# A change to a kernel

A Trainium2 kernel in raw Bass. Each change is traced through the code before it is run; then its result is given, and at the end why.

## The inputs

From the reference program:

~~~python
D_MODEL = 1024
BATCH = 1
SEQ = 128
DEPTH = 1
DEC_BATCH = 1
DEC_SEQ = 512
PAST_LEN = 256
GRID_W = 64
D_MIX = D_MODEL
D_RWKV = D_MIX // 2
D_CONV = D_MIX - D_RWKV
HEAD_DIM = 64
N_RWKV_HEADS = D_RWKV // HEAD_DIM
CONV_WIDTH = 31
LORA_W = 64
LORA_A = 64
LORA_G = 128
N_GROUPS = 4
N_EXP_PER_GROUP = 8
N_EXPERTS = N_GROUPS * N_EXP_PER_GROUP
TOP_K = 2
D_EXPERT = 256
N_MOD = 6
RMS_EPS = 1e-6
LN_EPS = 1e-5
GN_EPS = 64e-5
SHIFT_COLS = 3 * D_RWKV + LORA_W + LORA_A
IN_COLS = SHIFT_COLS + LORA_G + 2 * D_CONV
kernel_name = 'hymba_rwkv7_conformer_hmoe_diffusion_step'
~~~

The reference program's inputs, by name, type and shape:

~~~text
x_prompt: float32 [1, 128, 1024]
x_sample: float32 [1, 512, 1024]
state_rwkv: float32 [1, 1, 2, 8, 64, 64]
c: float32 [1, 1024]
c_ctx: float32 [1024]
ada_w: float32 [1, 1024, 6144]
ada_b: float32 [1, 6144]
norm1_g: float32 [1, 1024]
w_in: float32 [1, 1024, 2816]
tshift_mu: float32 [1, 2, 1664]
decay_w0: float32 [1, 2, 512]
decay_lora_b: float32 [1, 2, 64, 512]
iclr_a0: float32 [1, 2, 512]
iclr_lora_b: float32 [1, 2, 64, 512]
key_k: float32 [1, 2, 512]
key_a: float32 [1, 2, 512]
bonus_r_k: float32 [1, 2, 8, 64]
gate_lora_b: float32 [1, 128, 512]
gn_g: float32 [1, 512]
gn_b: float32 [1, 512]
conv_dw_w: float32 [1, 31, 512]
conv_dw_b: float32 [1, 512]
conv_ln_g: float32 [1, 512]
conv_ln_b: float32 [1, 512]
w_out: float32 [1, 1024, 1024]
norm2_g: float32 [1, 1024]
router_group_w: float32 [1, 1024, 4]
router_group_b: float32 [1, 4]
router_expert_w: float32 [1, 1024, 32]
router_expert_b: float32 [1, 32]
expert_w_gate: float32 [1, 32, 1024, 256]
expert_w_up: float32 [1, 32, 1024, 256]
expert_w_down: float32 [1, 32, 256, 1024]
final_norm_g: float32 [1024]
~~~

## The kernel

This version passes the check below. Parts that the changes do not touch are left out, as marked.

~~~python
from contextlib import ExitStack
import concourse.bass as bass
from concourse import mybir
F32 = mybir.dt.float32
I32 = mybir.dt.int32
U32 = mybir.dt.uint32
ALU = mybir.AluOpType
ACT = mybir.ActivationFunctionType
AX_X = mybir.AxisListType.X
P = 128
D = 1024
KD = D // P
TP, TS = 128, 512
T = TP + TS
TILES = T // P
DR = 512
PAIRS = DR // P
# ... lines 18 to 23 left out
RMS_EPS, LN_EPS, GN_EPS = 1e-6, 1e-5, 64e-5
# ... lines 25 to 32 left out
PAR = {}
_at = 0
for _name, _n in PAR_ROWS:
    PAR[_name] = _at
    _at += _n
NPAR = _at
# ... lines 39 to 44 left out
FIXED_EXPERTS = (0, 8, 16)
# ... lines 46 to 59 left out
COFF = {}
# ... lines 61 to 64 left out
NCONST = _at
NKEEP = COFF["lane_row"]
class Chain:
    def __init__(self, eng, sem):
        self.eng, self.sem, self.n = eng, sem, 0
# ... lines 70 to 73 left out
    def announce(self, ins, sem, n):
        ins.then_inc(sem, 1)
        self.eng.wait_ge(sem, n)
def build(nc, ins, consts, pos, outs):
    ctx = ExitStack()
    with ctx:
        def sem(name):
            return ctx.enter_context(nc.semaphore(name))
# ... lines 82 to 84 left out
        arena = ctx.enter_context(nc.sbuf_tensor("arena", [P, ARENA], F32))
        psum = [ctx.enter_context(nc.psum_tensor(f"bank{i}", [P, 512], F32)) for i in range(8)]
# ... lines 87 to 99 left out
            def take(self, *shape):
                n = 1
                for s in shape:
                    n *= s
                off = self.at
                self.at += n
                assert self.at <= self.end, (self.at, self.end)
                return view(off, *shape)
        keep = Region(0)
        cst = keep.take(NKEEP)
        par = keep.take(NPAR)
# ... lines 111 to 115 left out
        def const(name):
            at, n = COFF[name], dict(CONSTS)[name]
            return cst[:, at:at + n] if at < NKEEP else late[:, at - NKEEP:at - NKEEP + n]
# ... lines 119 to 179 left out
        modrows = dram("modrows", [2, 6 * D])
# ... lines 181 to 189 left out
        d_self, a_self, g_self = sem("vector_step"), sem("scalar_step"), sem("pool_step")
# ... lines 191 to 220 left out
        def ada_load(m):
# ... lines 222 to 226 left out
            if m >= 4:
# ... lines 228 to 231 left out
                sp.dma_start(adab[0:2, m % 2],
                             ins["ada_b"][0:1, m * 512:(m + 1) * 512].broadcast_to([2, 512])).then_inc(s_adab[m % 2], 16)
# ... lines 234 to 236 left out
        def sp_front():
            sp = nc.sync
            sp.dma_start(cst, consts[:, 0:NKEEP]).then_inc(s_const, 16)
# ... lines 240 to 264 left out
        def z_taken_by_scalar(chain, n):
# ... lines 266 to 289 left out
            nc.scalar.activation(dst[:, ZS:ZS + HALF - TP], lo[:, TP:HALF], ACT.Copy).then_inc(s_zeva, 1)
        def act_front():
# ... lines 292 to 335 left out
            for part in range(2):
# ... lines 337 to 339 left out
                for k in (4 * part, 4 * part + 1):
                    for c, cols in enumerate((slice(0, P), slice(P, T))):
                        ins_ = nc.scalar.activation(hT[:, k, cols], hT[:, k, cols], ACT.Identity,
                                                    bias=modcol[:, 0, 2 * k + c:2 * k + c + 1],
                                                    scale=modcol[:, 1, 2 * k + c:2 * k + c + 1])
# ... lines 345 to 637 left out
        BANK = {use: bank for uses in USES.values() for use, bank in uses}
        FILLED, READ = {}, {}
# ... lines 640 to 668 left out
        def sp_mix():
            sp = nc.sync
            for ev, u, i in order("sp") + [("final", NU - 1, 0)]:
# ... lines 672 to 713 left out
                elif ev == "final":
# ... lines 715 to 719 left out
                    for c in range(2):
                        sp.dma_start(mrow[16 * c:16 * c + 16], modrows[c, 3 * D:5 * D].rearrange("(a p) -> a p", p=P)
                                     ).then_inc(s_rw, 16)
                    sp.dma_start(mrow[32:40], ins["norm2_g"][0].rearrange("(a p) -> a p", p=P)).then_inc(s_rw, 16)
                    sp.dma_start(rw_[:, :, 0:4], ins["router_group_w"][0].rearrange("(k p) n -> p k n", p=P)
                                 ).then_inc(s_rw, 16)
                    sp.dma_start(rw_[:, :, 4:36], ins["router_expert_w"][0].rearrange("(k p) n -> p k n", p=P)
                                 ).then_inc(s_rw, 16)
                    sp.dma_start(rb[:, 0:4], ins["router_group_b"].broadcast_to([P, 4])).then_inc(s_rw, 16)
                    sp.dma_start(rb[:, 4:36], ins["router_expert_b"].broadcast_to([P, 32])).then_inc(s_rw, 16)
# ... lines 730 to 739 left out
        def act_mix(chain, events):
            act = nc.scalar
            for ev, u, i in events:
# ... lines 743 to 748 left out
                if ev == "xl":
                    act.wait_ge(s_zeva, ZDONE[12])
                    act.wait_ge(s_zevd, ZDONE[12])
                    for d in range(2):
                        for n, (off, ln, at) in enumerate([(ZP, TP, 0), (ZS, TS, TP)]):
                            seg = (d, 0, off, ln, 0)
                            c = PAR["mu"] + 13 * d + 12
                            chain.announce(nc.scalar.activation(xlora[:, d, at:at + ln], previous(zlora, seg), ACT.Copy,
                                                                scale=par[:, c:c + 1]), s_xlA, 2 * d + n + 1)
# ... lines 758 to 793 left out
                elif ev == "square":
                    act.wait_ge(s_shiftD, 3 * u + 2)
                    for n, s in enumerate(segs):
                        ins_ = nc.scalar.activation(T0[:, s[4]:s[4] + s[3]], XK[:, s[4]:s[4] + s[3]], ACT.Square,
                                                    scale=pcol("kk", s[0], s[1]))
# ... lines 799 to 1094 left out
        def pe_mix(events):
            pe = nc.tensor
            for ev, u, i in events:
# ... lines 1098 to 1188 left out
                elif ev[:-1] in ("merge_y", "merge_z"):
                    wait_read(pe, u, "q0")
                    lo, hi = slice(0, 32), slice(32, 64)
                    for name in ({"merge_y": "y", "merge_z": "z"}[ev[:-1]],):
                        for h in (int(ev[-1]),):
# ... lines 1194 to 1198 left out
                            for n in range(16):
                                p_ = 16 * h + n
                                c = slice(32 * n, 32 * n + 32)
                                bank = psum[BANK[f"{name}{h}"]]
# ... lines 1203 to 1272 left out
        NB = 6
        ebuf = [ARENA - (n + 1) * EXPERT for n in range(NB)]
# ... lines 1275 to 1279 left out
        LAST_USE = {k: n for n, (_tile, _ranks) in enumerate(ROWS) for k in _ranks}
# ... lines 1281 to 1283 left out
        late = regp.take(NCONST - NKEEP)
        after_late = regp.at
        x2, sh2b = regp.take(TILES, D), regp.take(2, D)
        regs = Region(low, ebuf[2])
        conv = regs.take(4, CT)
        xtmp_at = regs.at
        sq_p, rstd_p = regs.take(PAIRS, TP), regs.take(PAIRS, TP)
        assert regs.at <= unit_at + 2 * GC * C + 2 * COLS
        xtmp, xsq = view(xtmp_at, D), regs.take(D)
        rega = Region(wbase, unit_at)
        sq_c, sq_y = rega.take(4, CT), rega.take(PAIRS, TS)
        rstd, rstd_y = rega.take(CT), rega.take(PAIRS, TS)
        g1b, gain2 = regs.take(2, D), regs.take(2, D)
        h2, sq_pos = regs.take(D), regs.take(D)
        rwg, lgc = regs.take(2, KD * 36), regs.take(2, 36)
        lg, sel, cand, top8, low4 = regs.take(36), regs.take(32), regs.take(32), regs.take(8), regs.take(4)
        xT = view(zbase + 3 * PAIRS * ZT + ZT, KD, P)
        regx = Region(zbase + 3 * PAIRS * ZT + 8 * C, zbase + 3 * PAIRS * ZT + ZT)
        mcol, lgrow, gcol = regx.take(40), regx.take(72), regx.take(2, KD)
        mrow = view(zbase + 3 * PAIRS * ZT + ZT + DR + T, P)
        regl = Region(keep.at - 2 * DR, keep.at)
        rw_, rb = regl.take(KD, 36), regl.take(36)
# ... lines 1306 to 1311 left out
        s_modb, s_conv_in = sem("mod_rows_landed"), sem("conv_landed")
        s_rw = sem("router_landed")
        s_gmean, s_gvar, s_gate = sem("head_means"), sem("head_variances"), sem("gates_summed")
        s_gd, s_gsq, s_gstd, s_gv, s_mixa = (sem(n) for n in (
# ... lines 1316 to 1322 left out
        s_rwsum, s_rwtaken = (sem(n) for n in ("router_parts_summed", "router_parts_taken"))
        HC = [(0, 328), (328, CT)]
        MCOL, LROW, LBC = 200, 240, 320
# ... lines 1326 to 1330 left out
        def sp_out():
            sp = nc.sync
            sp.wait_ge(s_gvar, 5)
# ... lines 1334 to 1336 left out
            for c in (1, 0):
                sp.dma_start(g1b[:, c], modrows[c:c + 1, 2 * D:3 * D].broadcast_to([P, D])).then_inc(s_x2in, 16)
            sp.wait_ge(s_cn, 4)
            for c in (1, 0):
                sp.dma_start(gain2[:, c], modrows[c:c + 1, 4 * D:5 * D].broadcast_to([P, D])).then_inc(s_modb, 16)
# ... lines 1342 to 1356 stand in the diff
            sp = nc.sync
            n = turn_of(i)
            b = ebuf[n % NB]
            if i < len(FIXED_EXPERTS):
                e = FIXED_EXPERTS[LOADS[i] - FIXED]
            else:
                e = sp.value_load(eid[0:1, LOADS[i]:LOADS[i] + 1].bitcast(I32), min_val=0, max_val=NEXP - 1)
            for m, name in enumerate(("expert_w_gate", "expert_w_up", "expert_w_down")):
                if n >= NB:
                    done = LAST_USE[LOADS[n - NB]] + 1
                    if m == 0:
                        sp.wait_ge(s_gu, done)
                    if m == 2:
                        sp.wait_ge(s_edown, done)
                landed = s_edw[n % NB] if m == 2 else s_egu[n % NB]
                sp.dma_start(view(b + 2048 * m, 2048), ins[name][0, bass.ds(e, 1)].rearrange(
                    "o (p c) f -> p (o c f)", p=P)).then_inc(landed, 16)
        def pe_out():
            pe = nc.tensor
            def y_mean(j):
                if j >= 2:
                    pe.wait_ge(s_gv, 2 + j - 2)
# ... lines 1379 to 1384 left out
            def y_var(j):
                pe.wait_ge(s_gsq, 4 + j + 1)
                nc.tensor.matmul(psum[2 + j % 2][:, :], headones, sq_y[:, j], start=True, stop=True).then_inc(s_gvar, 1)
            def y_gate(j):
                if j >= 2:
                    pe.wait_ge(s_mixa, j - 1)
                else:
                    pe.wait_ge(s_gateb, 32)
                    pe.wait_ge(s_gv, 1)
                nc.tensor.matmul(psum[j % 2][:, :], gateb[:, j * P:(j + 1) * P], gsig[:, TP:T],
                                 start=True, stop=True).then_inc(s_gate, 1)
            def router_rows(step):
                if step == 0:
                    pe.wait_ge(s_s0, 2)
                    pe.wait_ge(s_rw, 16 * 7)
                    nc.tensor.transpose(psum[6][:, MCOL:MCOL + 40], mrow[0:40, :], ident[0:40, 0:40]).then_inc(s_rwsum, 1)
                elif step == 1:
                    pe.wait_ge(s_rwtaken, 1)
# ... lines 1403 to 1407 left out
                    mm.then_inc(s_rwsum, 1)
                else:
                    pe.wait_ge(s_rwtaken, 2)
                    nc.tensor.matmul(psum[6][:, LBC:LBC + 72], ones[0:1, :], lgrow[0:1, :],
                                     start=True, stop=True).then_inc(s_rwsum, 1)
# ... lines 1413 to 1428 left out
            mm.then_inc(s_gvar, 1)
# ... lines 1430 to 1444 left out
            nc.tensor.matmul(psum[4][:, :], headones, ysum[:, :, 0:TP], start=True, stop=True).then_inc(s_gmean, 1)
# ... lines 1446 to 1449 left out
            mm.then_inc(s_gate, 1)
            router_rows(0)
            pe.wait_ge(s_wout, 16)
            def turn(q):
                i = WTILES[q]
                for h, taken in ((0, s_xTa), (1, s_xTd)):
# ... lines 1456 to 1458 left out
                    else:
                        pe.wait_ge(s_mixa, 5)
# ... lines 1461 to 1464 left out
            def logits(q):
                i = WTILES[q]
                if q == 0:
                    pe.wait_ge(s_rwtaken, 3)
# ... lines 1469 to 1477 left out
            for q, i in enumerate(WTILES):
                if i == 0:
                    pe.wait_ge(s_mixa, 5)
                for n in range(2):
                    if q >= 2:
                        pe.wait_ge(s_x2, 2 * (q - 2) + n + 1)
                    elif q == 1 and n == 0:
                        pe.wait_ge(s_mixa, 4)
                    for c in range(8):
                        if q == 0 and n == 0:
                            pe.wait_ge(s_mixa if c < 4 else s_mixc, c % 4 + 1)
# ... lines 1489 to 1494 left out
                    if q == 0 and n == 0:
                        pe.wait_ge(s_gsq, 9)
# ... lines 1497 to 1503 stand in the diff
                if 0 < q < TILES - 1:
# ... lines 1505 to 1508 left out
        def dve_out(chain):
            dve = nc.vector
            def y_centre(j, n):
                dve.wait_ge(s_gmean, n)
                chain.announce(nc.vector.scalar_tensor_tensor(ysum[:, j, TP:T], psum[2 + j % 2][:, :], -1.0 / 64,
                                                              ysum[:, j, TP:T], ALU.mult, ALU.add),
                               s_gd, j + 1 if j < 2 else 4 + j + 1)
            def y_variance(j):
                dve.wait_ge(s_gvar, j + 2)
                chain.announce(nc.vector.tensor_scalar(rstd_y[:, j], psum[2 + j % 2][:, :], 1.0 / 64, GN_EPS,
                                                       ALU.mult, ALU.add), s_gv, j + 2)
# ... lines 1520 to 1531 left out
            dve.wait_ge(s_gvar, 1)
# ... lines 1533 to 1538 left out
            def conv_normed(j):
                dve.wait_ge(s_gstd, 1)
                chain.announce(nc.vector.tensor_tensor(conv[:, j], conv[:, j], rstd, ALU.mult), s_cn, j + 1)
            def y_mixed(j):
                y = ysum[:, j, TP:T]
                g, b_ = PAR["gng"] + j, PAR["gnb"] + j
                dve.wait_ge(s_gstd, j + 2)
                chain(nc.vector.scalar_tensor_tensor(y, y, par[:, g:g + 1], rstd_y[:, j], ALU.mult, ALU.mult))
                dve.wait_ge(s_gate, j + 1)
# ... lines 1548 to 1561 left out
            for j in range(PAIRS):
                y_mixed(j)
            dve.wait_ge(s_rwsum, 1)
            chain(nc.vector.tensor_copy(mcol, psum[6][:, MCOL:MCOL + 40]))
# ... lines 1566 to 1591 stand in the diff
                if q:
                    dve.wait_ge(s_lg, q)
                chain.announce(nc.vector.tensor_copy(xT[:, 4:8], psum[5][:, :].rearrange("p (k t) -> p k t", t=P)),
# ... lines 1595 to 1607 stand in the diff
                o = slice(n * 512, n * 512 + 512)
                dve.wait_ge(s_wo, 2 * q + n + 1)
                chain(nc.vector.tensor_tensor(xtmp[:, o], psum[2 * ((q + 1) % 2) + n][:, :], g1b[:, int(i > 0), o], ALU.mult))
                chain.announce(nc.vector.tensor_tensor(x2[:, i, o], x2[:, i, o], xtmp[:, o], ALU.add), s_x2, 2 * q + n + 1)
            def expert_input(q):
# ... lines 1613 to 1621 left out
                chain.announce(nc.vector.scalar_tensor_tensor(h2, h2, small[:, 16 + i:17 + i], sh2b[:, int(i > 0)],
                                                            ALU.mult, ALU.add), s_h2, q + 1)
            def top_two(q):
                i = WTILES[q]
                im, im4 = const("expiota"), const("expiota")[:, 0:4]
# ... lines 1627 to 1633 left out
                chain(nc.vector.tensor_scalar(gexp[:, i], lg[:, 0:4], gate, None, ALU.subtract))
                chain(nc.vector.tensor_scalar(sel, const("group_of"), group, -1e30, ALU.not_equal, ALU.mult))
# ... lines 1636 to 1643 left out
                chain(nc.vector.tensor_tensor(both[:, i], oh[:, 0, i], oh[:, 1, i], ALU.add))
                after = total if q == TILES - 1 else before_[:, WTILES[q + 1]]
# ... lines 1646 to 1662 stand in the diff
                expert_input(q + 1)
            q = TILES - 1
            taken(q - 1)
            residual(q, 0)
            top_two(q - 1)
            residual(q, 1)
# ... lines 1669 to 1671 left out
        def act_out(chain):
            act = nc.scalar
            def square(j):
                act.wait_ge(s_gd, j + 1 if j < 2 else 4 + j + 1)
                chain.announce(nc.scalar.activation(sq_y[:, j], ysum[:, j, TP:T], ACT.Square), s_gsq, 4 + j + 1)
# ... lines 1677 to 1683 left out
            act.wait_ge(s_gv, 1)
            chain(nc.scalar.activation(rstd, rstd, ACT.Ln))
            chain.announce(nc.scalar.activation(rstd, rstd, ACT.Exp, scale=-0.5), s_gstd, 1)
# ... lines 1687 to 1689 left out
            for pair in ((0, 1), (2, 3)):
                for j in pair:
                    act.wait_ge(s_gv, j + 2)
                    chain(nc.scalar.activation(rstd_y[:, j], rstd_y[:, j], ACT.Ln))
                    chain.announce(nc.scalar.activation(rstd_y[:, j], rstd_y[:, j], ACT.Exp, scale=-0.5), s_gstd, j + 2)
            act_mix(chain, [("final", LAST, 0)])
            for j in range(4):
                act.wait_ge(s_cn, j + 1)
                g, b_ = PAR["clg"] + j, PAR["clb"] + j
                chain.announce(nc.scalar.activation(conv[:, j], conv[:, j], ACT.Silu, bias=par[:, b_:b_ + 1],
# ... lines 1700 to 1708 stand in the diff
                    act.wait_ge(s_lg, q)
                chain.announce(nc.scalar.activation(xT[:, 0:4], psum[4][:, :].rearrange("p (k t) -> p k t", t=P),
                                                  ACT.Copy), s_xTa, q + 1)
            for q, i in enumerate(WTILES):
                if i:
# ... lines 1714 to 1719 stand in the diff
                    taken(q)
# ... lines 1721 to 1744 left out
        NG = 4
        regm = Region(zbase, wbase)
        xe, xeT = regm.take(NG, D), regm.take(2, KD, P)
# ... lines 1748 to 1755 stand in the diff
        OVB, OVX, OVP = NLOAD % NB, NTILE % NG, NSTAT % 2
        LASTP = (NSTAT + 1) % 2
        OVSTEP = 8
        rege = Region(ebuf[NB - 1], ebuf[2])
# ... lines 1760 to 1762 left out
        s_edw = [sem(f"expert_down_landed{b}") for b in range(NB)]
# ... lines 1764 to 1766 left out
        s_ids = sem("expert_lists_ready")
        OV_LOADS = len(range(OVB, NLOAD, NB))
# ... lines 1769 to 1775 left out
        s_tab, s_slotst = sem("slots_ready"), sem("slots_stored")
        s_gat = [sem(f"expert_rows_gathered{b}") for b in range(NG)]
# ... lines 1778 to 1780 left out
            "expert_rows_turned", "xeT_low_ready", "xeT_high_ready"))
# ... lines 1782 to 1789 stand in the diff
        def dve_route(chain):
            dve = nc.vector
# ... lines 1792 to 1797 stand in the diff
                chain(nc.vector.tensor_scalar(vals[:, at, 1], tok, float(k * T - MISS), None, ALU.add))
            dve.wait_ge(s_cnt, 1)
            chain(nc.vector.scalar_tensor_tensor(key[e_], counts[e_], 32.0, const("key_row")[e_], ALU.mult, ALU.add))
            chain(nc.vector.scalar_tensor_tensor(kc[e_], psum[4][e_, 32:33], 32.0, const("key_col")[e_], ALU.mult, ALU.add))
            chain(nc.vector.tensor_scalar(gt[e_], key[e_], kc[e_], None, ALU.is_gt))
            chain(nc.vector.tensor_reduce(rank[e_], gt[e_], AX_X, ALU.add))
            chain.announce(nc.vector.tensor_scalar(onehot[e_], const("lane_row")[e_, 0:32], rank[e_], None, ALU.is_equal),
                           s_diag, 1)
            v3 = [32, 3, 32]
            chain(nc.vector.tensor_tensor(prod[e_], onehot[e_].unsqueeze(1).broadcast_to(v3),
                                          const("rank_rows")[e_].rearrange("p (v e) -> p v e", e=32), ALU.mult))
            chain(nc.vector.tensor_reduce(vec[e_], prod[e_], AX_X, ALU.add))
            chain.announce(nc.vector.tensor_tensor(diag[e_], ident[e_, e_].unsqueeze(1).broadcast_to(v3),
                                                   vec[e_].unsqueeze(2).broadcast_to(v3), ALU.mult), s_diag, 2)
# ... lines 1812 to 1877 left out
            nc.tensor.matmul(in_expert, const("before"), both.rearrange("p i e -> p (i e)"), start=True, stop=False)
# ... lines 1879 to 1881 left out
            nc.tensor.matmul(psum[0][0:2, 0:32], const("lanes")[0:32, 0:2], onehot[0:32],
                             start=True, stop=True).then_inc(s_vec, 1)
# ... lines 1884 to 1899 left out
        def act_table():
            act = nc.scalar
            act.wait_ge(s_tab, 1)
            act.dma_start(slots.rearrange("(p a) b -> p a b", p=P), tab.bitcast(I32)).then_inc(s_slotst, 16)
        def gather(pool, n):
            if n >= NG:
                pool.wait_ge(s_et, n - NG + 1)
            pool.indirect_dma_start(out=xe[:, n % NG], out_offset=None, in_=h2d,
                                    in_offset=At(ap=tab[:, ROWS[n][0], 0:1].bitcast(U32), axis=0),
                                    bounds_check=T - 1, oob_is_err=False).then_inc(s_gat[n % NG], 16)
# ... lines 1910 to 1914 left out
        def pool_experts(chain):
            pool = nc.gpsimd
            pool.wait_ge(s_tab, 1)
# ... lines 1918 to 1920 left out
            pool.indirect_dma_start(out=yexp, out_offset=At(ap=tab[:, ROWS[NSTAT][0], 1:2].bitcast(U32), axis=0),
                                    in_=xe[:, NG - 1], in_offset=None,
                                    bounds_check=2 * T - 1, oob_is_err=False).then_inc(s_clear, 16)
            pool.wait_ge(s_clear, 16)
# ... lines 1925 to 1928 left out
        def overflow_rounds(engine):
            engine.wait_ge(s_ids, 2)
# ... lines 1931 to 1933 left out
        def sp_overflow():
            sp = nc.sync
            rounds = overflow_rounds(sp)
# ... lines 1937 to 1947 left out
            sp.dma_start(x2e, x2d.rearrange("(i p) d -> p i d", p=P)).then_inc(s_fg, 16)
            sp.dma_start(fgain, ins["final_norm_g"].rearrange("(o n) -> o n", o=1).broadcast_to([P, D])
                         ).then_inc(s_fg, 16)
            sp.wait_ge(s_escat[0], rounds * 16 + 16 * (OV_SCATTERS + 1))
            sp.wait_ge(s_escat[1], 16 * (NSTAT // 2))
        def pool_overflow():
            pool = nc.gpsimd
            rounds = overflow_rounds(pool)
            last_token, last_row = pool.to_reg(T - 1), pool.to_reg(2 * T - 1)
            with pool.Fori(0, rounds) as i:
                pool.wait_ge(s_escat[0], i * 16 + 16 * OV_SCATTERS)
                pool.wait_ge(s_slotst, 16)
                pool.dma_start(rtab.unsqueeze(1).bitcast(I32), slot_column(i + NTILE)).then_inc(s_rtab, 16)
# ... lines 1961 to 1963 left out
                pool.indirect_dma_start(out=xe[:, OVX], out_offset=None, in_=h2d,
                                        in_offset=At(ap=rtab[:, 0:1].bitcast(U32), axis=0),
                                        bounds_check=last_token, oob_is_err=False).then_inc(s_gat[OVX], 16)
# ... lines 1967 to 1971 left out
            scatter(pool, NSTAT - 2)
# ... lines 1973 to 1979 stand in the diff
        def pe_overflow():
            pe = nc.tensor
            rounds = overflow_rounds(pe)
            with pe.Fori(0, rounds) as i:
                pe.wait_ge(s_gat[OVX], i * 16 + 16 * (OV_GATHERS + 1))
                pe.wait_ge(s_eTa, i + NSTAT)
                pe.wait_ge(s_eTd, i + NSTAT)
                for c in range(KD):
                    mm = nc.tensor.transpose(psum[c // 4][:, (c % 4) * P:(c % 4 + 1) * P], xe[:, OVX, c::KD], ident)
# ... lines 1989 to 2010 left out
            pe.wait_ge(s_gat[NSTAT % NG], 16 * (NSTAT // NG + 1))
            pe.wait_ge(s_eTa, rounds + NSTAT)
            pe.wait_ge(s_eTd, rounds + NSTAT)
# ... lines 2014 to 2016 left out
            pe.wait_ge(s_eTa, rounds + (NSTAT + 1))
            pe.wait_ge(s_eTd, rounds + (NSTAT + 1))
            for k in ROWS[NSTAT][1]:
                n = turn_of(LOADS.index(k))
                pe.wait_ge(s_egu[n % NB], EGU_FROM[n % NB] + 32 * (n // NB + 1))
# ... lines 2022 to 2027 left out
            pe.wait_ge(s_hid, rounds + (NSTAT + 1))
            pe.wait_ge(s_hT, rounds + NSTAT)
# ... lines 2030 to 2032 left out
            pe.wait_ge(s_hT, rounds + (NSTAT + 1))
            pe.wait_ge(s_eod, rounds + NSTAT)
            for k in ROWS[NSTAT][1]:
                n = turn_of(LOADS.index(k))
                pe.wait_ge(s_edw[n % NB], 16 * (n // NB + 1))
# ... lines 2038 to 2044 left out
        def act_overflow():
            act = nc.scalar
            rounds = overflow_rounds(act)
            with act.Fori(0, rounds) as i:
                act.wait_ge(s_et, i * OVSTEP + (NSTAT + OVSTEP))
                act.wait_ge(s_gu, i + NSTAT)
                nc.scalar.activation(xeT[:, OVP, 0:4], psum[0][:, :].rearrange("p (k t) -> p k t", t=P),
                                     ACT.Copy).then_inc(s_eTa, 1)
                act.wait_ge(s_gu, i + (NSTAT + 1))
                nc.scalar.activation(hid[:, OVP], psum[2 + OVP][:, 0:256], ACT.Silu).then_inc(s_silu2, 1)
            act.wait_ge(s_et, rounds * OVSTEP + (NSTAT + 1))
            nc.scalar.activation(xeT[:, LASTP, 0:4], psum[0][:, :].rearrange("p (k t) -> p k t", t=P),
                                 ACT.Copy).then_inc(s_eTa, 1)
            act.wait_ge(s_gu, rounds + (NSTAT + 1))
            nc.scalar.activation(hid[:, LASTP], psum[2 + LASTP][:, 0:256], ACT.Silu).then_inc(s_silu2, 1)
        def dve_overflow():
            dve = nc.vector
            rounds = overflow_rounds(dve)
            with dve.Fori(0, rounds) as i:
# ... lines 2064 to 2069 left out
                nc.vector.tensor_copy(hidT[:, OVP], psum[4][:, 0:256].rearrange("p (k t) -> p k t", t=P)).then_inc(s_hT, 1)
                dve.wait_ge(s_rtab, i * 16 + 16)
# ... lines 2072 to 2078 stand in the diff
                nc.vector.scalar_tensor_tensor(eo[:, 2, 512:1024], psum[6][:, :], rtab[:, 2:3], eo[:, 2, 512:1024],
                                               ALU.mult, ALU.mult).then_inc(s_eod, 1)
            dve.wait_ge(s_et, rounds * OVSTEP + (NSTAT + 1))
            nc.vector.tensor_copy(xeT[:, LASTP, 4:8], psum[1][:, :].rearrange("p (k t) -> p k t", t=P)).then_inc(s_eTd, 1)
            dve.wait_ge(s_silu2, rounds + (NSTAT + 1))
            nc.vector.tensor_tensor(hid[:, LASTP], hid[:, LASTP], psum[2 + LASTP][:, 256:512], ALU.mult).then_inc(s_hid, 1)
            dve.wait_ge(s_ht, rounds + (NSTAT + 1))
            nc.vector.tensor_copy(hidT[:, LASTP], psum[4][:, 0:256].rearrange("p (k t) -> p k t", t=P)).then_inc(s_hT, 1)
# ... lines 2087 to 2093 stand in the diff
            nc.vector.scalar_tensor_tensor(eo[:, 0, 512:1024], psum[6][:, :], w, eo[:, 0, 512:1024], ALU.mult, ALU.mult
                                           ).then_inc(s_eod, 1)
        def wview(b):
            gu = view(b, 4096).rearrange("p (m c f) -> p m c f", m=2, c=KD)
            return gu, view(b + 4096, 2, D)
        def column_tiles(n):
            ranks = ROWS[n][1]
            w = P // len(ranks)
            return [(slice(w * j, w * j + w), ebuf[turn_of(LOADS.index(k)) % NB]) for j, k in enumerate(ranks)]
        def pe_experts():
            pe = nc.tensor
            def turn(n):
                pe.wait_ge(s_gat[n % NG], 16 * (n // NG + 1))
# ... lines 2107 to 2109 left out
                for c in range(KD):
                    mm = nc.tensor.transpose(psum[c // 4][:, (c % 4) * P:(c % 4 + 1) * P], xe[:, n % NG, c::KD], ident)
                mm.then_inc(s_et, 1)
            def gate_up(n):
                pe.wait_ge(s_eTa, n + 1)
                pe.wait_ge(s_eTd, n + 1)
# ... lines 2116 to 2121 stand in the diff
                    for r, b in column_tiles(n):
                        gu, _ = wview(b)
                        mm = nc.tensor.matmul(psum[2 + n % 2][r, :], xeT[:, n % 2, c, r], gu[:, :, c, :],
                                              start=(c == 0), stop=(c == KD - 1))
                mm.then_inc(s_gu, 1)
            def down(n):
# ... lines 2128 to 2136 left out
                for k in ROWS[n][1]:
                    i = LOADS.index(k)
                    pe.wait_ge(s_edw[i % NB], 16 * (i // NB + 1))
                for h in range(2):
                    for c in range(2):
                        for r, b in column_tiles(n):
                            _, wd = wview(b)
# ... lines 2144 to 2149 stand in the diff
                if n + 1 < NSTAT:
                    turn(n + 1)
                down(n)
        def act_experts(chain):
            act = nc.scalar
            def turned(n):
                act.wait_ge(s_et, n + 1)
                if n >= 2:
# ... lines 2158 to 2163 stand in the diff
                act.wait_ge(s_gu, n + 1)
                chain.announce(nc.scalar.activation(hid[:, n % 2], psum[2 + n % 2][:, 0:256], ACT.Silu), s_silu2, n + 1)
                if n + 1 < NSTAT:
                    turned(n + 1)
        def dve_experts(chain):
# ... lines 2169 to 2174 left out
                             s_eTd, n + 1)
# ... lines 2176 to 2181 stand in the diff
                dve.wait_ge(s_edown, n + 1)
# ... lines 2183 to 2187 left out
            def last_marks():
                chain(nc.vector.tensor_copy(last_at, tab[:, ROWS[NSTAT][0], 0:1].bitcast(I32)))
                for i in range(TILES):
# ... lines 2191 to 2198 stand in the diff
                chain.announce(nc.vector.tensor_tensor(hid[:, n % 2], hid[:, n % 2], psum[2 + n % 2][:, 256:512],
# ... lines 2200 to 2220 left out
        def pe_end():
            pe = nc.tensor
            rounds = overflow_rounds(pe)
# ... lines 2224 to 2230 left out
            def last(i):
                for h in range(2):
                    mm = nc.tensor.matmul(psum[2 * (i % 2) + h][:, :], last_hot[:, i], eo[:, 0, 512 * h:512 * h + 512],
                                          start=False, stop=True)
                mm.then_inc(s_ysum, 1)
            second(0)
            second(1)
            pe.wait_ge(s_eod, rounds + (NSTAT + 1))
            last(0)
            last(1)
            for i in range(2, TILES):
                second(i)
# ... lines 2243 to 2249 stand in the diff
                chain(nc.vector.tensor_tensor(x2e[:, i, 0:512], x2e[:, i, 0:512], psum[2 * (i % 2)][:, :], ALU.add))
                chain.announce(nc.vector.tensor_tensor(x2e[:, i, 512:D], x2e[:, i, 512:D], psum[2 * (i % 2) + 1][:, :],
                                                       ALU.add), s_xf, i + 1)
            residual(0)
            for i in range(TILES):
                if i + 1 < TILES:
                    residual(i + 1)
# ... lines 2257 to 2273 left out
        def _(sp):
# ... lines 2275 to 2278 left out
            for n in range(len(FIXED_EXPERTS)):
# ... lines 2280 to 2290 stand in the diff
            sp_end()
# ... lines 2292 to 2328 left out
def _constants():
# ... lines 2330 to 2340 left out
    c["lanes"] = np.tile(i[:, None], (1, 8)) + 128.0 * np.arange(8)[None]
# ... lines 2342 to 2393 left out
~~~

## The check

Each version is built for the chip and then run in the instruction-level simulator with its race detector on. The run must end, and the outputs must be finite and agree with the reference within bounds. A version can fail by a data race, a semaphore race, a deadlock, NaN or inf, wrong values, a read of memory that it has not written, or a refusal by the build. The simulator fills memory that was never written with NaN and refuses most reads of bytes that still belong to an earlier tile. The race detector takes semaphore waits and drains, with what follows from them, as order. Queue order serves between TensorE's matmuls and transposes, except in the row-tile case below; on another engine it does not order a compute instruction's write after an earlier compute instruction's read, whatever the distance. It also counts as data races, when nothing orders them, two engines on one PSUM bank and 32-partition quadrant, reads included; two matmuls from different row tiles of one tiling mode into one bank and quadrant; and two Pool instructions in which different Q7 cores both read or both write the same 16 partitions, the cores being counted from each operand's start partition. A wait on an engine's compute instruction covers its earlier compute instructions. Most reads of SBUF or PSUM bytes last written under another tensor's name are refused, padding included.

## Change 1, to the kernel above

~~~diff
--- before.py
+++ after.py
@@ -1342,15 +1342,15 @@
             sp.wait_ge(s_mixa, 1)
             sp.dma_start(x2[:, 4], tok_src(4)).then_inc(s_x2in, 16)
             sp.dma_start(h2, ins["norm2_g"].broadcast_to([P, D])).then_inc(s_modb, 16)
+            sp.wait_ge(s_mixa, PAIRS)
+            for c in (1, 0):
+                sp.dma_start(sh2b[:, c], modrows[c:c + 1, 3 * D:4 * D].broadcast_to([P, D])).then_inc(s_modb, 16)
+            sp.dma_start(late, consts[:, NKEEP:NCONST]).then_inc(s_modb, 16)
             sp.wait_ge(s_s0, 2)
             for a in range(8):
                 sp.dma_start(outs["new_state"][0, 0, a // 4, 2 * (a % 4):2 * (a % 4) + 2].rearrange("h v k -> v h k"),
                              SL[0:64, a].rearrange("v (h k) -> v h k", h=2)).then_inc(s_finst, 16)
             sp.wait_ge(s_finst, 128)
-            sp.wait_ge(s_mixa, PAIRS)
-            for c in (1, 0):
-                sp.dma_start(sh2b[:, c], modrows[c:c + 1, 3 * D:4 * D].broadcast_to([P, D])).then_inc(s_modb, 16)
-            sp.dma_start(late, consts[:, NKEEP:NCONST]).then_inc(s_modb, 16)
         def turn_of(i):
             return i if i < NEXP - len(ROWS[NTILE - 1][1]) else i + 1
         def experts_load(i):
@@ -1497,7 +1497,7 @@
                         nc.tensor.matmul(psum[5][:, :], headones, sq_p.rearrange("p j t -> p (j t)"),
                                          start=True, stop=True).then_inc(s_gvar, 1)
                         router_rows(1)
-                    if q == 0 and n == 1:
+                    if q == 1 and n == 0:
                         router_rows(2)
                     if q == TILES - 1 and n == 0:
                         turn(q - 1)
@@ -1566,26 +1566,28 @@
             chain.announce(nc.vector.scalar_tensor_tensor(
                 gcol, mcol[:, 0:32].rearrange("p (c m k) -> p c m k", m=2, k=KD)[:, :, 1], 1.0,
                 mcol[:, 32:40].unsqueeze(1).broadcast_to([P, 2, KD]), ALU.add, ALU.mult), s_rwtaken, 1)
+            def prompt_scaled():
+                dve.wait_ge(s_gvar, 6)
+                chain.announce(nc.vector.tensor_scalar(rstd_p, psum[5][:, :].rearrange("p (j t) -> p j t", t=TP),
+                                                       1.0 / 64, GN_EPS, ALU.mult, ALU.add), s_gv, 6)
+            def prompt_mixed():
+                dve.wait_ge(s_gstd, 6)
+                for j in range(PAIRS):
+                    g = PAR["gng"] + j
+                    chain(nc.vector.scalar_tensor_tensor(yp[:, j], yp[:, j], par[:, g:g + 1], rstd_p[:, j],
+                                                         ALU.mult, ALU.mult))
+                dve.wait_ge(s_gate, 5)
+                for j in range(PAIRS):
+                    b_ = PAR["gnb"] + j
+                    ins_ = nc.vector.scalar_tensor_tensor(yp[:, j], yp[:, j], par[:, b_:b_ + 1],
+                                                          psum[7][:, j * P:(j + 1) * P], ALU.add, ALU.mult)
+                    if j < PAIRS - 1:
+                        chain(ins_)
+                chain.announce(ins_, s_mixa, 5)
             yp = ysum[:, :, 0:TP]
             dve.wait_ge(s_gmean, 6)
             chain.announce(nc.vector.scalar_tensor_tensor(yp, psum[4][:, :].rearrange("p (j t) -> p j t", t=TP),
                                                           -1.0 / 64, yp, ALU.mult, ALU.add), s_gd, 9)
-            dve.wait_ge(s_gvar, 6)
-            chain.announce(nc.vector.tensor_scalar(rstd_p, psum[5][:, :].rearrange("p (j t) -> p j t", t=TP),
-                                                   1.0 / 64, GN_EPS, ALU.mult, ALU.add), s_gv, 6)
-            dve.wait_ge(s_gstd, 6)
-            for j in range(PAIRS):
-                g = PAR["gng"] + j
-                chain(nc.vector.scalar_tensor_tensor(yp[:, j], yp[:, j], par[:, g:g + 1], rstd_p[:, j],
-                                                     ALU.mult, ALU.mult))
-            dve.wait_ge(s_gate, 5)
-            for j in range(PAIRS):
-                b_ = PAR["gnb"] + j
-                ins_ = nc.vector.scalar_tensor_tensor(yp[:, j], yp[:, j], par[:, b_:b_ + 1],
-                                                      psum[7][:, j * P:(j + 1) * P], ALU.add, ALU.mult)
-                if j < PAIRS - 1:
-                    chain(ins_)
-            chain.announce(ins_, s_mixa, 5)
             dve.wait_ge(s_x2in, 16 * (TILES + 2))
             def taken(q):
                 dve.wait_ge(s_xt2, 2 * q + 2)
@@ -1595,13 +1597,6 @@
                              s_xTd, q + 1)
             def residual(q, n):
                 i = WTILES[q]
-                if q == 0 and n == 1:
-                    dve.wait_ge(s_rw, 16 * 7)
-                    for c in range(2):
-                        chain(nc.vector.tensor_tensor(rwg[:, c].rearrange("p (k e) -> p k e", e=36), rw_,
-                                                      gcol[:, c].unsqueeze(2).broadcast_to([P, KD, 36]), ALU.mult))
-                    dve.wait_ge(s_rwsum, 2)
-                    chain.announce(nc.vector.tensor_copy(lgrow[0:1], psum[6][0:1, LROW:LROW + 72]), s_rwtaken, 2)
                 if i and n == 0:
                     dve.wait_ge(s_pos2, 16 * i)
                     chain(nc.vector.tensor_tensor(x2[:, i], x2[:, i], sq_pos, ALU.add))
@@ -1646,17 +1641,28 @@
                 chain.announce(nc.vector.tensor_tensor(after, before_[:, i], both[:, i], ALU.add), s_oh, q + 1)
                 chain.announce(nc.vector.tensor_tensor(t3[:, i:i + 1], top8[:, 1:2], top8[:, 0:1], ALU.subtract), s_mx, q + 1)
             chain(nc.vector.memset(before_[:, WTILES[0]], 0.0))
-            for n in range(2):
-                residual(0, n)
+            residual(0, 0)
+            prompt_scaled()
+            dve.wait_ge(s_rw, 16 * 7)
+            for c in range(2):
+                chain(nc.vector.tensor_tensor(rwg[:, c].rearrange("p (k e) -> p k e", e=36), rw_,
+                                              gcol[:, c].unsqueeze(2).broadcast_to([P, KD, 36]), ALU.mult))
+            dve.wait_ge(s_rwsum, 2)
+            chain.announce(nc.vector.tensor_copy(lgrow[0:1], psum[6][0:1, LROW:LROW + 72]), s_rwtaken, 2)
+            residual(0, 1)
             dve.wait_ge(s_modb, 16 * 6)
             for c in range(2):
                 chain(nc.vector.scalar_tensor_tensor(gain2[:, c], gain2[:, c], 1.0, h2, ALU.add, ALU.mult))
-            dve.wait_ge(s_rwsum, 3)
-            chain.announce(nc.vector.tensor_tensor(lgc, psum[6][:, LBC:LBC + 72].rearrange("p (c e) -> p c e", e=36),
-                                                   rb.unsqueeze(1).broadcast_to([P, 2, 36]), ALU.add), s_rwtaken, 3)
             expert_input(0)
             for q in range(TILES - 2):
+                if q == 0:
+                    prompt_mixed()
                 residual(q + 1, 0)
+                if q == 0:
+                    dve.wait_ge(s_rwsum, 3)
+                    chain.announce(nc.vector.tensor_tensor(
+                        lgc, psum[6][:, LBC:LBC + 72].rearrange("p (c e) -> p c e", e=36),
+                        rb.unsqueeze(1).broadcast_to([P, 2, 36]), ALU.add), s_rwtaken, 3)
                 taken(q)
                 residual(q + 1, 1)
                 top_two(q)
@@ -1700,9 +1706,6 @@
                                                   scale=par[:, g:g + 1]), s_mixc, j + 1)
             act.wait_ge(s_gd, 9)
             chain.announce(nc.scalar.activation(sq_p, ysum[:, :, 0:TP], ACT.Square), s_gsq, 9)
-            act.wait_ge(s_gv, 6)
-            chain(nc.scalar.activation(rstd_p, rstd_p, ACT.Ln))
-            chain.announce(nc.scalar.activation(rstd_p, rstd_p, ACT.Exp, scale=-0.5), s_gstd, 6)
             def taken(q):
                 act.wait_ge(s_xt2, 2 * q + 1)
                 if q:
@@ -1714,6 +1717,11 @@
                     if q:
                         act.wait_ge(s_x2, 2 * (q - 1) + 1)
                     act.dma_start(sq_pos, pos[(i - 1) * P:i * P, :]).then_inc(s_pos2, 16)
+                if q == 0:
+                    nc.scalar.preload_act_table_set("natural_log_exp_and_others")
+                    act.wait_ge(s_gv, 6)
+                    chain(nc.scalar.activation(rstd_p, rstd_p, ACT.Ln))
+                    chain.announce(nc.scalar.activation(rstd_p, rstd_p, ACT.Exp, scale=-0.5), s_gstd, 6)
                 if q:
                     taken(q - 1)
                 if q == TILES - 1:
@@ -1748,8 +1756,9 @@
         hid, hidT = regm.take(2, 256), regm.take(2, 2, P)
         eo = regm.take(3, D)
         rtab = regm.take(4)
+        last_at, last_hot = regm.take(1), regm.take(TILES, P)
         gain_step, gain_first = regm.take(D), view(ebuf[NB - 1] - D, D)
-        last_at, last_hot = regm.take(1), regm.take(TILES, P)
+        take_first, take_step = regm.take(P), regm.take(P)
         assert after_late <= ebuf[NB - 1] - D
         NSTAT = NTILE - 1
         NLOAD = NEXP - len(ROWS[NSTAT][1])
@@ -1782,8 +1791,8 @@
         s_gu, s_silu2, s_hid, s_ht, s_hT, s_edown, s_eod = (sem(n) for n in (
             "gate_up_summed", "gate_silu_done", "hidden_ready", "hidden_turned", "hiddenT_ready", "down_summed",
             "expert_out_ready"))
-        s_ysum, s_gain, s_clear, s_acc = (sem(n) for n in (
-            "last_rows_summed", "row_gains_ready", "last_rows_cleared", "first_rows_added"))
+        s_ysum, s_gain, s_clear, s_acc, s_grow = (sem(n) for n in (
+            "last_rows_summed", "row_gains_ready", "last_rows_cleared", "first_rows_added", "gain_rows_spread"))
         s_ovgo = sem("overflow_dma_may_start")
         s_fg, s_xf, s_fout = sem("final_gains_landed"), sem("final_sum_ready"), sem("final_ready")
         from concourse.bass import IndirectOffsetOnAxis as At
@@ -1792,6 +1801,10 @@
             e_ = slice(0, 32)
             counts, in_expert = psum[4][:, 0:32], psum[5][:, 0:32 * TILES].rearrange("p (i e) -> p i e", e=32)
             tok = const("lanes")[:, 0:TILES]
+            two = [2, P]
+            chain(nc.vector.tensor_scalar(take_step[0:2], const("lanes")[0:2, 0:1].broadcast_to(two), 2.0, -1.0, ALU.mult, ALU.add))
+            chain.announce(nc.vector.tensor_scalar(take_first[0:2], const("lanes")[0:2, 0:1].broadcast_to(two), -1.0, 1.0,
+                                                   ALU.mult, ALU.add), s_gain, 1)
             for k in range(2):
                 at = slice(k * TILES, (k + 1) * TILES)
                 chain(nc.vector.tensor_scalar(vals[:, at, 0], tok, float(-MISS), None, ALU.add))
@@ -1973,7 +1986,7 @@
             scatter(pool, NSTAT - 1)
         def pool_end(chain):
             pool = nc.gpsimd
-            pool.wait_ge(s_fg, 64)
+            pool.wait_ge(s_fg, 48)
             for i in range(TILES):
                 pool.wait_ge(s_fin_in[i], XT_FRONT[i] + 32)
                 chain.announce(nc.gpsimd.tensor_tensor(x2e[:, i], x2e[:, i], ya[:, i], ALU.add), s_acc, i + 1)
@@ -2072,7 +2085,7 @@
                 dve.wait_ge(s_escat[0], i * 16 + 16 * OV_SCATTERS)
                 nc.vector.scalar_tensor_tensor(eo[:, 2], gain_step, rtab[:, 3:4], gain_first, ALU.mult, ALU.add
                                                ).then_inc(s_gain, 1)
-                dve.wait_ge(s_gain, i + 1)
+                dve.wait_ge(s_gain, i + 4)
                 dve.wait_ge(s_edown, i * OVSTEP + (NSTAT + OVSTEP))
                 nc.vector.scalar_tensor_tensor(eo[:, 2, 0:512], psum[5][:, :], rtab[:, 2:3], eo[:, 2, 0:512],
                                                ALU.mult, ALU.mult)
@@ -2087,7 +2100,7 @@
             dve.wait_ge(s_escat[0], rounds * 16 + 16 * (OV_SCATTERS + 1))
             nc.vector.scalar_tensor_tensor(eo[:, 0], gain_step, tab[:, ROWS[NSTAT][0], 3:4], gain_first, ALU.mult, ALU.add
                                            ).then_inc(s_gain, 1)
-            dve.wait_ge(s_gain, rounds + 1)
+            dve.wait_ge(s_gain, rounds + 4)
             dve.wait_ge(s_edown, rounds * OVSTEP + (NSTAT + 1))
             w = tab[:, ROWS[NSTAT][0], 2:3]
             nc.vector.scalar_tensor_tensor(eo[:, 0, 0:512], psum[5][:, :], w, eo[:, 0, 0:512], ALU.mult, ALU.mult)
@@ -2116,6 +2129,8 @@
                 for k in ROWS[n][1]:
                     i = LOADS.index(k)
                     pe.wait_ge(s_egu[i % NB], EGU_FROM[i % NB] + 32 * (i // NB + 1))
+                if n == 0:
+                    pe.wait_ge(s_gain, 3)
                 if n >= 2:
                     pe.wait_ge(s_hid, n - 1)
                 for c in range(KD):
@@ -2144,6 +2159,13 @@
                             mm = nc.tensor.matmul(psum[5 + h][r, :], hidT[:, n % 2, c, r], wd[:, c, h * 512:(h + 1) * 512],
                                                   start=(c == 0), stop=(c == 1))
                 mm.then_inc(s_edown, 1)
+            pe.wait_ge(s_fg, 16)
+            pe.wait_ge(s_gain, 1)
+            for take, bank in ((take_first, 5), (take_step, 2)):
+                for h in range(2):
+                    mm = nc.tensor.matmul(psum[bank + h][:, :], take[0:2], gain_step[0:2, 512 * h:512 * h + 512],
+                                          start=True, stop=True)
+                mm.then_inc(s_grow, 1)
             turn(0)
             for n in range(NSTAT):
                 gate_up(n)
@@ -2158,6 +2180,13 @@
                     act.wait_ge(s_gu, n - 1)
                 chain.announce(nc.scalar.activation(xeT[:, n % 2, 0:4], psum[0][:, :].rearrange("p (k t) -> p k t", t=P),
                                                   ACT.Copy), s_eTa, n + 1)
+            for n, (row, bank) in enumerate(((gain_first, 5), (gain_step, 2))):
+                act.wait_ge(s_grow, 2)
+                for h in range(2):
+                    ins_ = nc.scalar.activation(row[:, 512 * h:512 * h + 512], psum[bank + h][:, :], ACT.Copy)
+                    if h == 0:
+                        chain(ins_)
+                chain.announce(ins_, s_gain, n + 2)
             act.wait_ge(s_tab, 1)
             turned(0)
             for n in range(NSTAT):
@@ -2176,6 +2205,8 @@
             def gains(n):
                 if n >= 2:
                     dve.wait_ge(s_escat[n % 2], 16 * (n // 2))
+                if n == 0:
+                    dve.wait_ge(s_gain, 3)
                 chain(nc.vector.scalar_tensor_tensor(eo[:, n % 2], gain_step, tab[:, ROWS[n][0], 3:4], gain_first,
                                                      ALU.mult, ALU.add))
             def out(n):
@@ -2191,8 +2222,6 @@
                     chain(nc.vector.tensor_scalar(last_hot[:, i], const("lane_row"), float(P * i), last_at,
                                                   ALU.add, ALU.is_equal))
             dve.wait_ge(s_tab, 1)
-            dve.wait_ge(s_fg, 32)
-            chain(nc.vector.tensor_tensor(gain_step, gain_step, gain_first, ALU.subtract))
             turned(0)
             for n in range(NSTAT):
                 dve.wait_ge(s_silu2, n + 1)
@@ -2243,7 +2272,7 @@
                 last(i)
         def dve_end(chain):
             dve = nc.vector
-            dve.wait_ge(s_fg, 64)
+            dve.wait_ge(s_fg, 48)
             def residual(i):
                 dve.wait_ge(s_ysum, i + 1)
                 dve.wait_ge(s_acc, i + 1)
@@ -2280,11 +2309,11 @@
                 experts_load(n)
             sp.wait_ge(s_ids, 1)
             sp.wait_ge(s_h2st, 32 * TILES)
-            for n in range(len(FIXED_EXPERTS), NB):
+            sp.dma_start(gain_step[0:2], modrows[:, 5 * D:6 * D]).then_inc(s_fg, 16)
+            experts_load(len(FIXED_EXPERTS))
+            sp.wait_ge(s_gat[0], 16)
+            for n in range(len(FIXED_EXPERTS) + 1, NB):
                 experts_load(n)
-            sp.wait_ge(s_ids, 2)
-            sp.dma_start(gain_first, modrows[0:1, 5 * D:6 * D].broadcast_to([P, D])).then_inc(s_fg, 16)
-            sp.dma_start(gain_step, modrows[1:2, 5 * D:6 * D].broadcast_to([P, D])).then_inc(s_fg, 16)
             for n in range(NB, NLOAD):
                 experts_load(n)
             sp_overflow()
~~~

### Trace

1. The diff in order.
- `sp_out`: the `sh2b` and `late` DMAs, with their `s_mixa` wait, move ahead of the `s_s0` and `s_finst` waits.
- `pe_out`: `router_rows(2)` moves from q=0,n=1 to q=1,n=0 (bank 6, `s_rwtaken`, `s_rwsum`).
- `dve_out`: the prompt scaling and mixing become `prompt_scaled()` and `prompt_mixed()`; the `rwg`/`lgrow` block leaves `residual`; the main sequence is reordered (`rstd_p`, `xtmp`, `yp`, banks 5, 6, 7, `s_gv`, `s_mixa`, `s_rwtaken`).
- `act_out`: Ln/Exp on `rstd_p` move into the tile loop at q=0, after a table preload.
- `regm`: `last_at`/`last_hot` precede `gain_step`; `take_first`, `take_step` are new, 256 columns.
- Semaphores: new `s_grow`; `s_gain` gains three early increments; `s_fg` 64 becomes 48.
- `dve_route` builds the two selectors; `pe_experts` spreads gain rows through banks 5, 6, 2, 3; `act_experts` copies them out; `gains(0)` and `gate_up(0)` wait for `s_gain` 3; the DVE subtraction goes.
- SP main: a two-row DMA into `gain_step[0:2]`, and a wait on `s_gat[0]` before experts 4 and 5.

2. `sh2b`/`late` DMAs. `s_modb` still totals 6·16: `gain2` twice, `h2`, `sh2b` twice, `late`. They used to follow `s_finst` 128, the completion of the `SL` stores. Does `SL` share bytes with `late` or `sh2b`? The lines that place `SL` and `regp` are left out, so this stays open and is not counted.

3. Router handshake. PE at q=0,n=0 waits `s_gsq` 9, issues the bank 5 matmul (`s_gvar`, the 6 that DVE awaits), then `router_rows(1)` gives `s_rwsum` 2. DVE waits `s_rwsum` 2, copies `lgrow`, gives `s_rwtaken` 2. PE at q=1,n=0 takes `s_rwtaken` 2 and gives `s_rwsum` 3. DVE waits for it after `residual(1, 0)`, which needs only `s_wo` 3 from that same pass. `logits(0)` waits `s_rwtaken` 3. No cycle is visible in this chain.

4. `s_mixa` 5. It is now announced after `expert_input(0)`. If the prompt tile were `WTILES[1]`, PE would wait for 5 at q=1, while DVE gets through `prompt_mixed()` with `s_wo` 2, `s_gstd` 6 and `s_gate` 5 among its waits and no higher `s_wo`. ACT produces `s_gstd` 6 before its `taken` calls. That wait is satisfiable.

5. Memory of the moved prompt work. The placement is printed:
`xtmp_at = regs.at`
`sq_p, rstd_p = regs.take(PAIRS, TP), regs.take(PAIRS, TP)`
`xtmp, xsq = view(xtmp_at, D), regs.take(D)`
With PAIRS=4 and TP=128 each take is 512 columns. So `sq_p` is `xtmp_at`+0..511 and `rstd_p` is `xtmp_at`+512..1023. `xtmp` has D=1024 columns from the same start: `xtmp[:, 0:512]` is `sq_p`, and `xtmp[:, 512:1024]` is `rstd_p`. The diff leaves these lines alone.

6. Did the old order protect that overlay? DVE waited `s_gvar` 6 (PE has read `sq_p`), wrote `rstd_p`, waited `s_gstd` 6 (ACT finished), read `rstd_p` in four multiplies through `chain`, and only later called `residual(0, 0)`. Both halves were dead before `xtmp` was written.

7. The new order, first trip:
- `residual(0, 0)`: waits `s_wo` 1, writes `xtmp[:, 0:512]`, which is `sq_p`.
- `prompt_scaled()`: waits `s_gvar` 6, writes `rstd_p`, announces `s_gv` 6.
- `rwg` and `lgrow` work; wait `s_rwsum` 2.
- `residual(0, 1)`: waits `s_wo` 2, then writes `xtmp[:, o]` with `o = slice(512, 1024)`, which is `rstd_p`.
- `expert_input(0)`.
- `prompt_mixed()`: waits `s_gstd` 6 and reads `rstd_p[:, j]`.

8. Is `residual(0, 1)` ordered against ACT? After `s_gv` 6, ACT runs `activation(rstd_p, rstd_p, ACT.Ln)` and then the Exp that announces `s_gstd` 6. Between `prompt_scaled()` and the `xtmp` write, DVE waits on `s_rw` (router DMAs), `s_rwsum` 2 and `s_wo` 2. `s_rwsum` 2 comes from `router_rows(1)`, whose printed wait is `s_rwtaken` 1, a DVE signal sent before this point. `s_wo` 2 comes from PE's q=0,n=1 pass, which needs none of the printed ACT results after `s_gsq` 9; `s_mixc` also precedes it. The only wait on `s_gstd` 6 shown is in `prompt_mixed()`, later. The architecture page of the Trainium skill says that the engines are independent and unsynchronised concurrent access to the same memory is a hazard. DVE's write and ACT's read and write of `rstd_p` are therefore unordered.

9. Would one lucky schedule rescue the values? If ACT finishes first, `residual(0, 1)` still overwrites all of `rstd_p` with projection times `g1b`, and `prompt_mixed()` multiplies `yp` by that. If DVE writes first, ACT takes Ln of signed products. Either way prompt rows are wrong, with NaN possible. The missing order is met first, at the overlapping write.

10. The other half. DVE's `residual(0, 0)` write to `sq_p` needs `s_wo` 1. PE reads `sq_p` in the bank 5 matmul after its `s_gsq` 9 wait. If the left-out lines raise `s_wo` before that block, the write is also unordered with PE's read. The exact increment is not printed, so this is a second, likely race.

11. Gain rows. `lanes` column 0 holds 0 and 1 on partitions 0 and 1. `take_step` is 2x−1: −1, 1. `take_first` is 1−x: 1, 0. The products are row 0, and row 1 minus row 0, as before. Operands are fp32 on partitions 0..1 and each output is one bank. ACT overwrites `gain_step` only after `s_grow` 2, hence after PE's reads. `gate_up(0)` reuses bank 2 after `s_gain` 3. These close.

12. Counts. `s_gain`: 1 from DVE, 2 and 3 from ACT, then i+4 per overflow round and rounds+4 at the end; the waits agree. `s_fg`: 16 for `gain_step`, 16 for `x2e`, 16 for `fgain`, 48. These close. Whether the early write to bank 5 follows DVE's reads of `in_expert` depends on left-out routing lines and stays open. The size of `regm` cannot be formed from what is printed.

13. Weighing. The certain fault is step 8: `residual(0, 1)` writes the bytes of `rstd_p` while ACT's Ln/Exp on them is unordered with it, on every schedule. Step 9's corrupted values follow from the same overlay but come later than the conflict. The forecast is a data race reported in SBUF between VectorE and ScalarE, or in `sq_p` just before it.

Verdict before the run: it fails with a data race (chance of passing: 3 in 100).

### Result

The version failed with a data race.

~~~text
RaceCondition: Single-core race (core 0)
WRITE(arena) without proper synchronization with prior op READ(arena) which is PE instruction #2850, but this WRITE is only synchronized with PE instructions through #2849.
Prior Instruction I-9186 :  PE Matmult wait:S[head_squares]>=9 out=[dt.float32@bank5_set:[[512, 128], [1, 512]]] in=[dt.float32@arena_set+25100:[[53200, 128], [1, 512]], dt.float32@arena_set+128:[[53200, 128], [1, 128]]] start_tensor_calc=True stop_tensor_calc=True tile_size=(128, 128) tile_position=(0, 0)  update:S[head_variances]++1
Current Instruction I-4378 : DVE TensorTensor wait:S[w_out_summed]>=1 out=[dt.float32@arena_set+25100:[[53200, 128], [1, 512]]] in=[dt.float32@bank2_set:[[512, 128], [1, 512]], dt.float32@arena_set+28172:[[53200, 128], [1, 512]]] op=AluOpType.mult  update:S[vector_step]++1
~~~

## Trying a fix

Step 10, with step 8 behind it. arena+25100 is `sq_p` under `xtmp[:, 0:512]`; PE #2850 reads it, `w_out_summed` 1 covers only #2849. Repair: `prompt_scaled()`, with its `s_gvar` 6 wait, goes first, and both residual halves use `xtmp[:, 0:512]`, sparing `rstd_p`.

~~~diff
--- before.py
+++ after.py
@@ -1603,6 +1603,6 @@
                 o = slice(n * 512, n * 512 + 512)
                 dve.wait_ge(s_wo, 2 * q + n + 1)
-                chain(nc.vector.tensor_tensor(xtmp[:, o], psum[2 * ((q + 1) % 2) + n][:, :], g1b[:, int(i > 0), o], ALU.mult))
-                chain.announce(nc.vector.tensor_tensor(x2[:, i, o], x2[:, i, o], xtmp[:, o], ALU.add), s_x2, 2 * q + n + 1)
+                chain(nc.vector.tensor_tensor(xtmp[:, 0:512], psum[2 * ((q + 1) % 2) + n][:, :], g1b[:, int(i > 0), o], ALU.mult))
+                chain.announce(nc.vector.tensor_tensor(x2[:, i, o], x2[:, i, o], xtmp[:, 0:512], ALU.add), s_x2, 2 * q + n + 1)
             def expert_input(q):
                 i = WTILES[q]
@@ -1642,6 +1642,6 @@
                 chain.announce(nc.vector.tensor_tensor(t3[:, i:i + 1], top8[:, 1:2], top8[:, 0:1], ALU.subtract), s_mx, q + 1)
             chain(nc.vector.memset(before_[:, WTILES[0]], 0.0))
+            prompt_scaled()
             residual(0, 0)
-            prompt_scaled()
             dve.wait_ge(s_rw, 16 * 7)
             for c in range(2):
~~~

`s_gvar` 6 orders PE's read of `sq_p` before the first `xtmp` write, and `residual` no longer touches `rstd_p`, so `prompt_mixed()` stays late. Each `announce` waits for the add before `xtmp` is reused. No count or space changes, and the bank 5 matmul needs nothing from `residual(0, 0)`. The risks are a left-out user of `xtmp`, and the hidden questions of steps 2 and 12: `late` or `sh2b` over `SL`, and bank 5. A pass is somewhat likelier than not. Chance of passing: 66 in 100.

The patched version failed with a data race.

~~~text
PsumBankConflict: PSUM bank conflict (core 0): DVE READ(bank3) and the earlier PE WRITE(bank3) both use PSUM bank 3, partitions 0-31, and nothing orders them: the earlier instruction is PE instruction #3040 and engine DVE is only synchronized with PE instructions through #3035. Two engines may not access one 2048-byte PSUM bank within the same 32-partition quadrant at the same time, reads included and whether or not their bytes overlap (here partitions 0-127 on PE and 0-127 on DVE): the bank is one single-ported RAM per partition and the hardware does not arbitrate. On trn2 the NEFF runs to completion and NRT reports TRAINIUM_NC_ERROR_TYPE_PSUM_COLLISION (NRT_EXEC_COMPLETED_WITH_ERR, code 1004), a colliding read can return corrupted data and a colliding Activation or DVE write is mostly dropped; measured for every pairing of a PE write, an Activation read or write and a DVE read or write in one block, clean across quadrants and across banks. Order the two with a semaphore wait, or put them on different banks. (neuron-cc's scheduler fences such pairs, in a pass concourse does not run;
~~~

### A second try, on top of the first

The first fault is gone; another it hid shows. The message, cut at its end, has DVE reading bank 3, synchronised through PE #3035, against PE write #3040. `pe_experts` spreads `take_step` through banks 2 and 3 behind only `s_fg` 16 and `s_gain` 1. The change announces `s_gain` 1 at the top of `dve_route`, so it covers DVE's earlier reads, `residual` included, but none of the routing's. The printed expert reads of bank 3 follow `s_silu2`; the read is therefore likely in the left-out routing lines, and #3040 likely the second `take_step` product. The bank 5 reads of `in_expert` share the gap. PE needs a DVE signal after the routing's reads of the banks that the spread writes. Building both selectors at the head of the DVE part of `dve_experts` makes `s_gain` 1 that signal, for banks 2, 3, 5 and 6.

~~~diff
--- before.py
+++ after.py
@@ -1802,8 +1802,4 @@
             counts, in_expert = psum[4][:, 0:32], psum[5][:, 0:32 * TILES].rearrange("p (i e) -> p i e", e=32)
             tok = const("lanes")[:, 0:TILES]
-            two = [2, P]
-            chain(nc.vector.tensor_scalar(take_step[0:2], const("lanes")[0:2, 0:1].broadcast_to(two), 2.0, -1.0, ALU.mult, ALU.add))
-            chain.announce(nc.vector.tensor_scalar(take_first[0:2], const("lanes")[0:2, 0:1].broadcast_to(two), -1.0, 1.0,
-                                                   ALU.mult, ALU.add), s_gain, 1)
             for k in range(2):
                 at = slice(k * TILES, (k + 1) * TILES)
@@ -2222,4 +2218,8 @@
                     chain(nc.vector.tensor_scalar(last_hot[:, i], const("lane_row"), float(P * i), last_at,
                                                   ALU.add, ALU.is_equal))
+            two = [2, P]
+            chain(nc.vector.tensor_scalar(take_step[0:2], const("lanes")[0:2, 0:1].broadcast_to(two), 2.0, -1.0, ALU.mult, ALU.add))
+            chain.announce(nc.vector.tensor_scalar(take_first[0:2], const("lanes")[0:2, 0:1].broadcast_to(two), -1.0, 1.0,
+                                                   ALU.mult, ALU.add), s_gain, 1)
             dve.wait_ge(s_tab, 1)
             turned(0)
~~~

If `dve_experts` follows `dve_route` on DVE, `s_gain` 1 covers every routing read, so the spread cannot meet one. Counts and space stay the same: ACT still gives 2 and 3, and `gains(0)` waits for 3. No cycle is visible, since DVE announces before `turned(0)` and PE's routing products precede the spread. The risks are left-out code reusing the bytes of `lanes`, and the open placement of `late` and `sh2b` against `SL`. A pass is likelier than not. Chance of passing: 72 in 100.

The patched version passed the check.

The pass shows that announcing `s_gain` 1 from `dve_experts` instead of from the top of `dve_route` ends the bank 3 conflict, in the simulator, not on a chip. That `dve_experts` follows `dve_route` on DVE is not printed. It does not show which read met PE; the try guessed at left-out lines. "The bank 5 reads of `in_expert` share the gap" is unproven: no such DVE read is printed, and waits of PE in left-out routing lines may cover one. Putting banks 5 and 6 behind routing too may add order, and gives up the spread's overlap with routing.

## Why change 1 failed

The rule is the check's: a wait on an engine's compute instruction covers it and its earlier compute instructions, not a later read on the same engine. Before the change, `s_gvar` 6 protected `sq_p`, and DVE had finished with `rstd_p` before any `residual`.

The second fault falls under the check's PSUM rule: two engines on one bank and 32-partition quadrant need an order, even for reads. Before the change, `pe_experts` had no spread through banks 2 and 3, and its first writes there, in `gate_up(0)` for bank 2 and `gate_up(1)` for bank 3, came after `turn(0)`, which waits for a gather that itself follows `s_tab` 1; what raises `s_tab` is left out.

A chip could be harmed too: the architecture page of the Trainium skill calls unsynchronised access by independent engines to the same memory a hazard, and an early write would put projection products into the variance sums (not run).

The trace in hindsight. Steps 5 and 10 decided the first run: step 10 named the reported pair but held it open because the `s_wo` increment is left out, and the message settled that. Step 13 ranks step 8 above it as "The certain fault", but the write to `sq_p` in `residual(0, 0)` was met first, which the end of its forecast allows. Step 8's race on `rstd_p` was not reached, so no run shows it. In the patched version `xtmp[:, 0:512]` still shares the bytes of `sq_p`, but its first write follows `s_gvar` 6, and `residual` no longer writes `rstd_p`.

Step 11's "These close" is false for the gain rows: it checked when bank 2 is used again, not whether DVE had finished with bank 3 before the spread, and the second run failed there. Step 12 asked that question for bank 5 only. The pass does not settle it, since the patched version no longer writes bank 5 early.

The last pass settles, for the simulator, step 2's doubt about `SL`, as the early `sh2b` and `late` DMAs still stand. It also shows that `regm` fits.

To carry over. When work on a buffer is moved past another call, list every view sharing its bytes, and check that the waits before the overwriting instruction together, with what follows from them, cover the last use on every engine, not merely an earlier matmul on the same queue. Do the same for each PSUM bank that new work borrows: what it waits for has to cover the last read or write by another engine in the same bank and quadrants, and the next such access has to wait for the new work.
